# A change to a kernel

A Trainium2 kernel in Tile for eight cores. Each change is traced through the code before it is run; then its result is given, and at the end why.

## The inputs

From the reference program:

~~~python
D_MODEL = 1024
BATCH = 1
SEQ = 512
DEPTH = 2
N_A_LAYERS = DEPTH // 2
N_B_LAYERS = DEPTH - N_A_LAYERS
D_FF = 2816
EPS = 1e-6
NEG = -1e30
M_HEADS = 8
M_DV = D_MODEL // M_HEADS
M_DQK = M_DV // 2
M_CHUNK = 64
N_QH = 16
N_KVH = 4
HEAD_DIM = 64
CMP_BLOCK = 32
CMP_STRIDE = 16
CMP_HIDDEN = 256
SEL_BLOCK = 64
SEL_TOPK = 16
WINDOW = 512
Q_BLOCK = 64
FORCE_SCORE = 1e4
kernel_name = "yoco_mlstm_nsa_macaron"
_drawn_inputs = setup_float32
def setup_float32(seed: int = 0) -> dict:
    key = jax.random.key(0)
    k = jax.random.split(key, 20)
    f32 = jnp.float32
    def w(kk, shape, fan_in):
        return jax.random.normal(kk, shape, f32) * fan_in ** -0.5
    def gain(kk, shape):
        return 1.0 + 0.02 * jax.random.normal(kk, shape, f32)
    a_in = 2 * M_HEADS * M_DQK + M_HEADS * M_DV + 2 * M_HEADS + D_MODEL
    b_in = N_QH * HEAD_DIM + 3 * N_QH
    nb = jax.random.normal(k[6], (N_A_LAYERS, 2, M_HEADS), f32)
    return {
        "x": jax.random.normal(k[0], (BATCH, SEQ, D_MODEL), f32),
        "ffn_norm": gain(k[1], (DEPTH, 2, D_MODEL)),
        "ffn_w_in": w(k[2], (DEPTH, 2, D_MODEL, 2 * D_FF), D_MODEL),
        "ffn_w_out": w(k[3], (DEPTH, 2, D_FF, D_MODEL), D_FF),
        "mix_norm": gain(k[4], (DEPTH, D_MODEL)),
        "a_w_in": w(k[5], (N_A_LAYERS, D_MODEL, a_in), D_MODEL),
        "a_b_if": jnp.stack([-1.0 + 0.1 * nb[:, 0], 3.0 + 0.5 * nb[:, 1]], axis=1),
        "a_g_head": gain(k[7], (N_A_LAYERS, M_HEADS, M_DV)),
        "a_w_out": w(k[8], (N_A_LAYERS, M_HEADS * M_DV, D_MODEL), M_HEADS * M_DV),
        "kv_norm": gain(k[9], (D_MODEL,)),
        "kv_w": w(k[10], (D_MODEL, 6 * N_KVH * HEAD_DIM), D_MODEL),
        "cmp_pe": 0.02 * jax.random.normal(k[11], (2, CMP_BLOCK, HEAD_DIM), f32),
        "cmp_w1": w(k[12], (2, CMP_BLOCK * HEAD_DIM, CMP_HIDDEN), CMP_BLOCK * HEAD_DIM),
        "cmp_w2": w(k[13], (2, CMP_HIDDEN, HEAD_DIM), CMP_HIDDEN),
        "k_norm": gain(k[14], (3, HEAD_DIM)),
        "b_w_in": w(k[15], (N_B_LAYERS, D_MODEL, b_in), D_MODEL),
        "b_q_norm": gain(k[16], (N_B_LAYERS, HEAD_DIM)),
        "b_w_out": w(k[17], (N_B_LAYERS, N_QH * HEAD_DIM, D_MODEL), N_QH * HEAD_DIM),
    }
def setup_float32(seed=0):
    import zlib
    import numpy as np
    out = dict(_drawn_inputs(seed))
    spreads = {}
    factors = {'ffn_norm': 3.202,
     'a_g_head': 5.597,
     'kv_norm': 8.0,
     'cmp_pe': 8.0,
     'k_norm': 8.0,
     'b_q_norm': 8.0}
    for name, (base, spread) in spreads.items():
        noise = np.random.default_rng([zlib.crc32(name.encode()), seed]).standard_normal(out[name].shape)
        drawn = base * np.exp(spread * noise) if base else spread * noise
        out[name] = __import__('jax').numpy.asarray(drawn.astype(out[name].dtype))
    for name, factor in factors.items():
        out[name] = (out[name] * factor).astype(out[name].dtype)
    return out
def setup_inputs():
    return {k: jnp.asarray(v).astype(jnp.bfloat16) for k, v in setup_float32(0).items()}
~~~

## The kernel

This version passes the check below. Parts that the changes do not touch are left out, as marked.

~~~python
import ml_dtypes
import numpy as np
from contextlib import ExitStack
import concourse.bass as bass
from concourse import mybir
from concourse.kernels.custom_comms.mesh import tile_mesh_einops_device
F32 = mybir.dt.float32
F16 = mybir.dt.float16
BF = mybir.dt.bfloat16
I32 = mybir.dt.int32
AF = mybir.ActivationFunctionType
OP = mybir.AluOpType
AX = mybir.AxisListType
ET = mybir.EngineType
GROUPS = [list(range(8))]
C8 = ("core_a", "core_b", "hbm")
EPS = 1e-6
BIG = -1e30
# ... lines 19 to 24 stand in the diff
        "a_w_out": (None, C8, None),
        "b_w_out": (None, C8, None),
# ... lines 27 to 88 stand in the diff
    with ExitStack() as es:
        cp = es.enter_context(tc.tile_pool(name="const", bufs=1))
        wk = es.enter_context(tc.tile_pool(name="work", bufs=2))
        ps = es.enter_context(tc.tile_pool(name="psum", bufs=2, space=bass.MemoryType.PSUM))
        es.enter_context(tc.manual_schedule(engines={ET.PE, ET.Activation, ET.DVE, ET.SP}))
        def dump(name, ap):
            if DUMP is None or name not in DUMP:
                return
            d = nc.dram_tensor("dbg_" + name, list(ap.shape), ap.dtype)
# ... lines 98 to 126 stand in the diff
        for tt in range(2):
            dma(xin[0][:, tt, :], x[0, tt * 128 : tt * 128 + 128, :])
        idh = const(np.eye(128, dtype=np.float16), F16, "idh")
        idb = ct([128, 128], BF, "idb")
        fvr = ct([32, 128], BF, "fvr")
        dma(fvr[:], ins["ffn_norm"].rearrange("l j (a b) -> (l j a) b", b=128))
        vrow = ct([96, 128], BF, "vrow")
        V.memset(vrow[:], 0.0)
        wi = [[None, None], [None, None]]
        wo = [[None, None], [None, None]]
# ... lines 137 to 143 stand in the diff
                      src[:, n * q : n * q + n, bass.ds(pid * 352 + ab * 2816, 352)])
            wi[l][j] = w
        def load_wo(l, j, f):
            w = wt([128, 3, 1024], BF, "wo", bufs=2)
            f(w[:, 0:2, :], ins["ffn_w_out"][l, j, 0:256, :].rearrange("(a p) c -> p a c", p=128))
            f(w[0:96, 2, :], ins["ffn_w_out"][l, j, 256:352, :])
            wo[l][j] = w
        load_wi(0, 0, dma)
        for tt in range(2):
            dma(xin[1][:, tt, :], x[0, 256 + tt * 128 : 256 + tt * 128 + 128, :])
        key[0] = "ffn00"
        load_wo(0, 0, ld)
        key[0] = "vec"
# ... lines 157 to 163 left out
        key[0] = "own"
# ... lines 165 to 167 left out
        key[0] = "mlstm"
# ... lines 169 to 186 left out
        awo = wt([128, 1024], BF, "mo", bufs=1)
        ld(awo[:], ins["a_w_out"][0])
        key[0] = "ffn01"
        load_wi(0, 1, ld)
        load_wo(0, 1, ld)
        key[0] = "kv"
# ... lines 193 to 199 left out
        key[0] = "ffn10"
        load_wi(1, 0, ld)
        load_wo(1, 0, ld)
        key[0] = "cw"
        for i in range(2):
            src = ins["cmp_w1"][i].rearrange("(a p) c -> p a c", p=128)
# ... lines 206 to 208 left out
        key[0] = "attn"
# ... lines 210 to 212 left out
        for g in range(3):
            ld(wb[:, :, 128 + 2 * g : 130 + 2 * g], bwi[:, :, bass.ds(pid * 2 + 1024 + 16 * g, 2)])
        bwo = wt([128, 1024], BF, "mo", bufs=1)
        ld(bwo[:], ins["b_w_out"][0])
        tg_ = np.arange(512).reshape(4, 128).T
        ce = np.arange(31) * 16 + 31
        ok = ce[None, None, :] <= tg_[:, :, None]
        cm01 = const(ok.astype(np.float32), F32, "cm01", now=False)
        cmad = const(np.where(ok, 0.0, BIG).astype(np.float32), F32, "cmad", now=False)
# ... lines 222 to 243 stand in the diff
        V.memset(ones1[:], 1.0)
        negrow = ct([1, 128], F32, "negrow")
        V.memset(negrow[:], -1.0)
        onerow = ct([1, 128], BF, "onerow")
        V.memset(onerow[:], 1.0)
        epsr = ct([1, 256], F32, "epsr")
        V.memset(epsr[:], EPS)
        zrow = ct([1, 256], F32, "zrow")
        V.memset(zrow[:], 0.0)
        bsel = ct([128, 2], BF, "bsel")
# ... lines 254 to 277 left out
        class Act:
            def __init__(self, tile, gathered):
                self.t, self.g = tile, gathered
# ... lines 281 to 289 left out
        def gains():
            V.tensor_copy(idb[:], idh[:])
            vT = pt([128, 32], "tr", BF)
            T.transpose(vT[:], fvr[:], idb[0:32, 0:32])
            V.tensor_scalar(g38[:, 0:32], vT[:], 3.0 / 8, None, op0=OP.mult)
            V.tensor_copy(vec[:, 0:32], vT[:])
        def gains2():
            yield ("wait", "vec")
            vT = pt([128, 96], "tr", BF)
            T.transpose(vT[:], vrow[:], idb[0:96, 0:96])
            yield (0.05, 0.2)
# ... lines 301 to 307 stand in the diff
                junk = wt([128, 1024], BF, "s0xs", bufs=1)
                S.activation(junk[:], xin[X][:, tt, :], AF.Square, accum_out=ss[:, tt : tt + 1])
                yield (0, 1.05)
            x_ = wt([128, 2], F32, "s0x")
            V.tensor_scalar(x_[:], ss[:], 1.0 / 1024, EPS, op0=OP.mult, op1=OP.add)
            yield (0, 0.2)
            y = yield from rsq(x_[:], [128, 2])
            xT = wt([128, 8, 256], F16, "every", bufs=5)
# ... lines 316 to 323 stand in the diff
                    for d in range(4):
                        dd = q * 4 + d
# ... lines 326 to 336 left out
        hres = [ct([128, 8, 32], F32, f"h{X}") for X in range(2)]
        def own(X):
            p = pt([128, 8, 32], "tr", BF)
            for d in range(8):
                T.transpose(p[:, d, :], xown[X][:, d * 128 : d * 128 + 128], idb[0:32, 0:32])
            V.tensor_copy(hres[X][:], p[:])
        def project(X, ks, w, rhs, scale):
            part = wt([128, 8, 256], F16, "part")
            pv = part[:].rearrange("p s (d t) -> p d s t", t=32)
            nk = len(ks)
# ... lines 347 to 353 stand in the diff
            def evac(dp):
                q = ps_[dp][:].rearrange("p i (s t) -> p i s t", t=32)
                for i in range(2):
                    o = pv[:, 2 * dp + i]
                    if dp == 3 and i == 1 or dp == 1:
                        V.tensor_scalar(o, q[:, i], scale, None, op0=OP.mult)
                    else:
                        S.activation(o, q[:, i], AF.Copy, scale=scale)
            for dp in range(4):
                mms(dp, 0, nk)
                yield (0.262 * nk, 0)
# ... lines 365 to 375 stand in the diff
            s2 = wt([128, 2, 256], F16, "s2")
            V.tensor_tensor(s2[:], s1[:, 0:2, :], s1[:, 2:4, :], OP.add)
            yield (0, 0.46)
            return s2
        def accumulate(X, part):
            s2 = yield from exchange(X, part)
            h = hres[X][:].rearrange("p d t -> p (d t)")
# ... lines 383 to 387 left out
        def norm_gather(X, gcol):
            h = hres[X]
            sq = wt([128, 8, 32], BF, "sq")
            S.activation(sq[:], h[:], AF.Square)
            hg = wt([128, 8, 32], F32, "hg")
            if gcol is None:
                V.tensor_scalar(hg[:], h[:], 3.0 / 8, None, op0=OP.mult)
# ... lines 395 to 415 stand in the diff
            w = wi[l][j]
            hid = wt([128, 3, 256], F16, "hid")
            for m, M in enumerate(MS):
                ps_ = []
                for ab in range(2):
                    p = pt([128, 256], "pp")
                    for d in range(8):
                        c = ab * 352 + m * 128
                        T.matmul(a.like(p[:M]), lhsT=w[:, d, c : c + M], rhs=a.rhs(d), start=d == 0, stop=d == 7)
                    yield (1.05, 0)
                    ps_.append(p)
                    if ab == 0:
                        sl = wt([128, 256], F32, "sl")
                        if (l, j) == (1, 1):
                            th = wt([128, 256], F32, "th")
                            S.activation(th[:M], p[:M], AF.Tanh, scale=0.5)
# ... lines 432 to 441 stand in the diff
            yield (0, 0)
        def ffn(X, a, l, j):
            yield ("wait", f"ffn{l}{j}")
            hid = yield from hidden(X, a, l, j)
            w2 = wo[l][j]
            part = yield from project(X, MS, lambda n, d: w2[: MS[n], n, d * 128 : d * 128 + 128],
                                      lambda n: hid[: MS[n], n, :], 0.25 if (l, j) == (1, 1) else 0.5)
            return part
# ... lines 450 to 456 left out
        awg = awo[:].bitcast(F16)
        def fold_awo():
            yield ("wait", "mlstm")
# ... lines 460 to 466 stand in the diff
                V.tensor_copy(bf32[:, 0:1], bi[:, 0:1])
                V.tensor_scalar(bf32[:, 1:2], bi[:, 1:2], -1.0, None, op0=OP.mult)
            p1 = pt([128, 256], "pp")
# ... lines 470 to 472 left out
            p4 = pt([128, 256], "pp")
# ... lines 474 to 486 left out
            V.tensor_tensor_scan(frow[X][:], sp_[:], zrow[:], 0.0 if X == 0 else frow[0][:, 255:256], OP.add, OP.add)
            ur = wt([1, 256], F32, "gu")
            V.tensor_tensor(ur[:], li[:], frow[X][:], OP.add)
            sg = wt([128, 256], F32, "sg")
            S.activation(sg[:], p4[:], AF.Tanh, scale=0.5)
            yield (1.05, 0.2)
            S.activation(kT[:, X * 256 : X * 256 + 256], p2[0:64, :], AF.Copy)
            p3 = pt([128, 256], "pp")
# ... lines 495 to 502 stand in the diff
            yield (0, 0.4)
            tv = pt([128, 2, 128], "tr", F16)
# ... lines 505 to 510 left out
            cols = pt([128, 4], "tr")
# ... lines 512 to 524 left out
            V.tensor_copy(uc[:, 2 * X : 2 * X + 2], cols[:, 0:2])
            yield (0.8, 0.2)
            WT = []
            for s in range(2 * X + 2):
                if s < 2 * X:
                    src, lo = nm[:], 0
                elif s == 2 * X:
                    src, lo = nd[:, 0:2, :].rearrange("p a b -> p (a b)"), 0
# ... lines 533 to 539 stand in the diff
                yield (0.13, 0.25)
                W = wt([128, 256], F16, "W", bufs=4)
                V.tensor_tensor(W[:, lo:], E[:, :n], sp[:, :n], OP.mult)
                WT.append(W)
# ... lines 544 to 550 stand in the diff
                    T.matmul(num[:, tt, 0:129], lhsT=WT[s][:, tt * 128 : tt * 128 + 128], rhs=v1[:, s, :], start=s == 0, stop=s == ti)
            yield (0.3 + 0.3 * X, 0.2)
            ssc = wt([128, 2], F32, "ssc")
            for tt in range(2):
                jk = wt([128, 128], BF, "jk")
                S.activation(jk[:], num[:, tt, 0:128], AF.Square, accum_out=ssc[:, tt : tt + 1])
            t1 = wt([128, 2], F32, "mt1")
            V.scalar_tensor_tensor(t1[:], num[:, :, 128], -1.0, fl[:], OP.mult, OP.max)
            yield (0, 0.2)
            mx = wt([128, 2], F32, "mx")
# ... lines 561 to 582 left out
            part = yield from project(X, (128,), lambda n, d: awg[:, d * 128 : d * 128 + 128], lambda n: hT[:], 0.5)
# ... lines 584 to 591 left out
        kcT = ct([66, 32], F16, "kcT")
# ... lines 593 to 604 left out
        pb = ct([128, 2, 2], F32, "pb")
        def prepare():
            yield ("wait", "mlstm")
            gbp = pt([128, 64], "tr")
            T.matmul(gbp[:], lhsT=onerow[:], rhs=small[:], start=True, stop=True)
            yield (0.05, 0.2)
            V.tensor_scalar(gB[:], gbp[:], 3.0 / 16, None, op0=OP.mult)
            V.tensor_copy(sel[:, bass.ds(pidv * 32, 32)], idh[0:32, 0:32])
            yield (0, 0.2)
        def fold_kv():
            yield ("wait", "kv")
            for d in range(8):
                V.tensor_scalar(wkv[:, d, :], wkvb[:, d, :], vec[:, 48 + d : 49 + d], None, op0=OP.mult)
                yield (0, 0.6)
        def fold_wi():
            yield ("wait", "ffn10")
            wi2 = wi[1][0][:].bitcast(F16)
            for d in range(8):
# ... lines 623 to 629 stand in the diff
            for i in range(2):
                for ht in range(2):
                    for jj in range(16):
                        T.matmul(p[:, i, ht : ht + 1], lhsT=cw1[i][:, jj, ht * 128 : ht * 128 + 128],
# ... lines 634 to 640 stand in the diff
            S.activation(sq[:], raw[:], AF.Square)
            qg = wt([128, 256], F32, "hnqg")
            S.activation(qg[:], raw[:], AF.Copy, scale=g38[:, gcol : gcol + 1])
# ... lines 644 to 651 stand in the diff
            V.tensor_scalar(yb[:], bc(y[:], [128, 4, 64], 2), scale, None, op0=OP.mult)
            yield (0, 0.4)
            pb_ = pt([128, 256], "tr")
# ... lines 655 to 660 left out
        NCS = (15, 31)
        def kvstage(X, a):
# ... lines 663 to 668 left out
            S.activation(vT_[:], pv[:], AF.Copy)
            pk = pt([128, 256], "pp")
            for d in range(8):
                T.matmul(a.like(pk[:]), lhsT=wkv[:, d, 128:256], rhs=a.rhs(d), start=d == 0, stop=d == 7)
            yield (1.05, 0)
# ... lines 674 to 680 stand in the diff
                S.activation(kc2[i][0:64, t0 : t0 + 256], p[i * 64 : i * 64 + 64, :], AF.Copy)
                V.tensor_copy(kc2[i][64:128, t0 - 1 + lo : t0 + 255], p[i * 64 : i * 64 + 64, lo:])
            tv = pt([128, 2, 128], "tr", F16)
            for tt in range(2):
                T.transpose(tv[:, tt, :], vT_[:, tt * 128 : tt * 128 + 128], idh[:])
# ... lines 686 to 692 stand in the diff
            for i in range(2):
                ph = pt([128, 2, 16], "tr")
                n = N - c0
# ... lines 696 to 721 left out
            y = yield from rsq(x_[:N], [N, 1])
            kcn = wt([32, 64], F16, "kcn")
            V.scalar_tensor_tensor(kcn[:N], pk[:N, 0, :], y[:], gB[:N, :], OP.mult, OP.mult)
            for h in range(2):
                S.activation(vblk[h * 32 : h * 32 + N, h * 64 : h * 64 + 64], pk[:N, 1, :], AF.Copy, scale=0.5)
            yield (0, 0.4)
            tp = pt([64, 32], "tr", F16)
            T.transpose(tp[:, :N], kcn[:N], idh[:N, :N])
# ... lines 730 to 736 stand in the diff
            for d in range(8):
                T.matmul(a.like(pq[:]), lhsT=wb[:, d, 0:128], rhs=a.rhs(d), start=d == 0, stop=d == 7)
            yield (1.05, 0)
            pg = pt([128, 256], "pp")
            for d in range(8):
                T.matmul(a.like(pg[0:6]), lhsT=wb[:, d, 128:134], rhs=a.rhs(d), start=d == 0, stop=d == 7)
            qh = [wt([66, 256], F16, f"qh{h}") for h in range(2)]
# ... lines 744 to 749 left out
            yield ("wait", ("kvh", X))
            N = NCS[X]
            for h in range(2):
                for br in range(2):
                    for tt in range(2):
                        W = (2 * X + tt + 1) * 128
                        p = pt([128, 512], "pp")
                        T.matmul(p[:, :W], lhsT=qh[h][:, tt * 128 : tt * 128 + 128], rhs=kbr[br][:, :W], start=True, stop=False)
                        T.matmul(p[:, W - 128 : W], lhsT=idb[:], rhs=mts[:], start=False, stop=True)
# ... lines 759 to 770 stand in the diff
                for tt in range(2):
                    T.transpose(tp[:, tt * 128 : tt * 128 + 128], mpad[h][:, tt, :], idh[:])
                S.activation(qh[h][64:66, :], tp[64:66, :], AF.Copy)
                yield (0.1, 0.1)
            sm = wt([128, 2, 2, 32], F32, "csm")
            for tt in range(2):
                V.tensor_tensor(sm[:, tt, :, :N], sc[:, tt, :, :N], bc(cmad[:, 2 * X + tt, :N], [128, 2, N], 1), OP.add)
# ... lines 778 to 815 left out
            V.tensor_scalar(gq[:], tg[:], 1.0, 0.5, op0=OP.add, op1=OP.mult)
            tp = pt([128, 256], "tr", F16)
# ... lines 818 to 821 left out
            yield (0.2, 0.3)
# ... lines 823 to 829 stand in the diff
                        for j in range(ti + 1):
                            P, o = PT[h, br, j]
                            T.matmul(po[:, c : c + 65], lhsT=P[:, o + tt * 128 : o + tt * 128 + 128], rhs=vv[:, j, br, :], start=j == 0, stop=j == ti)
                T.matmul(po[:, 260:388], lhsT=pcT[:, tt * 128 : tt * 128 + 128], rhs=vblk[:], start=True, stop=True)
                yield (0.14 * (ti + 1) + 0.1, 0.2)
                p4 = po[:, 0:260].rearrange("p (c e) -> p c e", e=65)
# ... lines 836 to 855 left out
            part = yield from project(X, (128,), lambda n, d: bwo[:, d * 128 : d * 128 + 128], lambda n: oT[:], 1.0)
# ... lines 857 to 859 left out
        hown = [ct([32, 1024], F16, f"hown{X}") for X in range(2)]
        def place(X):
            for g in range(2):
                p = pt([32, 512], "tr")
                for d in range(4):
                    T.transpose(p[:, d * 128 : d * 128 + 128], hres[X][:, g * 4 + d, :], idf[:])
# ... lines 866 to 872 stand in the diff
            w2 = wo[1][1]
            yield ("wait", ("hown", X))
# ... lines 875 to 881 stand in the diff
                            T.matmul(p[:], lhsT=sel[:, tt * 128 : tt * 128 + 128], rhs=hown[X][:, c * 512 : c * 512 + 512], start=False, stop=False)
                    yield (1.05, 0)
                    o = part[:, 4 * c : 4 * c + 4, tt * 128 : tt * 128 + 128]
                    q = p[:].rearrange("p (s f) -> p s f", f=128)
                    V.tensor_scalar(o[:, 0:2], q[:, 0:2], 0.25, None, op0=OP.mult)
                    S.activation(o[:, 2:4], q[:, 2:4], AF.Copy, scale=0.25)
            yield (0, 0.6)
            s2 = yield from exchange(X, part)
            mine = wt([128, 256], BF, "fmine")
# ... lines 891 to 952 stand in the diff
~~~

## The check

Each version is built for the chip and then run in the instruction-level simulator with its race detector on. The run must end, and the outputs must be finite and agree with the reference within bounds. A version can fail by a data race, a semaphore race, a deadlock, NaN or inf, wrong values, a read of memory that it has not written, or a refusal by the build. The simulator fills memory that was never written with NaN and refuses most reads of bytes that still belong to an earlier tile. Tile gives a tile its slot at its first write; tiles of one tag take their slots in the order in which the code first writes them, while other ready work may be reordered; a deadlock over slots is found when the kernel is built.

## Change 1, to the kernel above

~~~diff
--- before.py
+++ after.py
@@ -19,6 +19,7 @@
 MAGIC = float(0x5F3759DF)
 DUMP = None
 DBG = False
+LOG = []
 def input_shard_spec():
     return {
         "ffn_w_out": (None, None, C8, None),
@@ -27,62 +28,248 @@
         "a_g_head": (None, C8, None),
         "a_b_if": (None, None, C8),
     }
-class Recorder:
-    def __init__(self, engine, last):
-        self._e, self._l = engine, last
+TABLES = {"Silu": (18,), "Tanh": (0, 18), "Exp": (0,), "Softplus": (1,)}
+ORDER_A = 14.0
+class Op:
+    __slots__ = ("eng", "emit", "cost", "func", "mode", "cols", "rd", "wr", "deps", "succ", "tail", "tiles", "bias", "idx", "start", "end", "tag")
+def region(ap):
+    if not isinstance(ap.offset, int):
+        return ap.tensor.name, 0, 128, 0, 1 << 30
+    pat = [tuple(p) for p in ap.ap]
+    ps = pat[0][0]
+    p0, f0 = (ap.offset // ps, ap.offset % ps) if ps else (0, ap.offset)
+    return ap.tensor.name, p0, p0 + pat[0][1], f0, f0 + 1 + sum(abs(st) * (n - 1) for st, n in pat[1:])
+def overlaps(a, b):
+    return a[1] < b[2] and b[1] < a[2] and a[3] < b[4] and b[3] < a[4]
+class Planner:
+    TICK = 3.413
+    def __init__(self):
+        self.ops = []
+        self.bias = 0.0
+        self.slot = {}
+        self.caps = {}
+        self.names = set()
+    def tile(self, name, tag, cap):
+        self.names.add(name)
+        self.slot[name] = tag
+        self.caps[tag] = cap
+    def add(self, eng, emit, cost, rd, wr, func=None, mode=None, cols=0, tag=""):
+        o = Op()
+        o.eng, o.emit, o.cost, o.func, o.mode, o.cols, o.tag = eng, emit, cost, func, mode, cols, tag
+        o.rd, o.wr = [region(a) for a in rd], [region(a) for a in wr]
+        o.tiles = {r[0] for r in o.rd + o.wr if r[0] in self.slot}
+        o.bias, o.idx, o.deps, o.succ, o.tail, o.start = self.bias, len(self.ops), set(), [], 0.0, None
+        self.ops.append(o)
+    @staticmethod
+    def lat(a, b):
+        if a.eng == b.eng:
+            return 0.12 if a.eng == "dve" else 0.0
+        return 0.2
+    def link(self):
+        wrs, rds, group = {}, {}, {}
+        for o in self.ops:
+            if o.eng == "pe":
+                t = o.wr[0][0]
+                if t in group:
+                    o.deps.add(group[t])
+                group[t] = o
+            for r in o.rd:
+                for w, q in wrs.get(r[0], ()):
+                    if overlaps(r, q):
+                        o.deps.add(w)
+                rds.setdefault(r[0], []).append((o, r))
+            for r in o.wr:
+                for w, q in wrs.get(r[0], ()):
+                    if overlaps(r, q):
+                        o.deps.add(w)
+                for w, q in rds.get(r[0], ()):
+                    if overlaps(r, q) and w is not o:
+                        o.deps.add(w)
+                same = lambda q: q[1] >= r[1] and q[2] <= r[2] and q[3] >= r[3] and q[4] <= r[4]
+                wrs[r[0]] = [(w, q) for w, q in wrs.get(r[0], ()) if not same(q)] + [(o, r)]
+                rds[r[0]] = [(w, q) for w, q in rds.get(r[0], ()) if not same(q)]
+            o.deps.discard(o)
+        for o in self.ops:
+            for d in o.deps:
+                d.succ.append(o)
+        for o in reversed(self.ops):
+            o.tail = o.cost + max((self.lat(o, q) + q.tail for q in o.succ), default=0.0)
+    def rate(self, cols, t):
+        k = int(t // self.TICK)
+        if cols.get(k - 1, 0) < 3060:
+            return 1.2e3
+        return 1.95e3 if cols.get(k - 2, 0) >= 3060 else 2.4e3
+    def schedule(self, dummy):
+        import heapq
+        self.link()
+        ops = self.ops
+        users = {}
+        for o in ops:
+            for t in o.tiles:
+                users[t] = users.get(t, 0) + 1
+        slots = {tag: [0.0] * n for tag, n in self.caps.items()}
+        gang = {}
+        for o in ops:
+            for r in o.wr:
+                if o.eng == "pe" and self.slot.get(r[0]) == "tr":
+                    gang.setdefault(r[0], set()).add(o)
+        for t, w in gang.items():
+            gang[t] = {d for o in w for d in o.deps if d not in w and t not in d.tiles}
+        held, last_use = set(), {}
+        left = {o: len(o.deps) for o in ops}
+        ready = {e: [] for e in ("pe", "act", "dve", "dma", "coll")}
+        rt = {}
+        def release(o):
+            rt[o] = max((d.end + self.lat(d, o) for d in o.deps), default=0.0)
+            ready[o.eng].append(o)
+        for o in ops:
+            if not left[o]:
+                release(o)
+        free = {e: 0.0 for e in ready}
+        free["pe"] = 0.5
+        cols, table, mode = {}, 0, None
+        out, done, ends = [], 0, []
+        while done < len(ops):
+            best = None
+            for e, cand in ready.items():
+                pick = None
+                for o in cand:
+                    s = max(free[e], rt[o])
+                    if e == "coll":
+                        s = max(s, free["dma"] - 0.45)
+                    if e == "dma" and len(ends) >= 3:
+                        s = max(s, ends[-3] if o.cols else 0.0)
+                    need = [self.slot[t] for t in o.tiles if t not in held]
+                    ok = all(d.start is not None for t in o.tiles if t not in held for d in gang.get(t, ()))
+                    for tag in need if ok else ():
+                        sl = slots[tag]
+                        if len(sl) < need.count(tag):
+                            ok = False
+                            break
+                        s = max(s, sorted(sl)[need.count(tag) - 1])
+                    if not ok:
+                        continue
+                    pen = 0.0
+                    if o.func in TABLES and table not in TABLES[o.func]:
+                        pen = 0.6
+                    k = (s + pen, -(o.tail + o.bias))
+                    if pick is None:
+                        pick = (k, o, s)
+                    else:
+                        w = 0.06 if e != "act" else 0.12
+                        if k[0] < pick[0][0] - w or (k[0] <= pick[0][0] + w and k[1] < pick[0][1]):
+                            pick = (k, o, s)
+                if pick and (best is None or pick[2] < best[2]):
+                    best = pick
+            if best is None:
+                stuck = {e: [(o.tag, sorted(o.tiles), o.idx) for o in c[:6]] for e, c in ready.items() if c}
+                for t in held:
+                    if self.slot[t] in ("tr", "pp", "qh0") and users[t]:
+                        print(t, [(q.tag, q.start is not None, [(d.tag, d.idx, sorted(d.tiles)) for d in q.deps if d.start is None][:4]) for q in ops if t in q.tiles][-6:])
+                raise RuntimeError(f"slots: {stuck} free {({k: len(v) for k, v in slots.items()})}")
+            _, o, s = best
+            e = o.eng
+            if e == "pe":
+                while dummy and s - free["pe"] > 0.45:
+                    t = free["pe"]
+                    c = 512 / self.rate(cols, t)
+                    cols[int((t + c) // self.TICK)] = cols.get(int((t + c) // self.TICK), 0) + 512
+                    out.append((t, -1, dummy))
+                    free["pe"] = t + c + 0.12
+                s = max(s, free["pe"])
+            for t in o.tiles:
+                if t not in held:
+                    sl = slots[self.slot[t]]
+                    sl.sort()
+                    s = max(s, sl.pop(0))
+                    held.add(t)
+            if e == "pe":
+                c = max(0.026, o.cols / self.rate(cols, s) + 0.002)
+                if o.mode != mode:
+                    c += 0.06
+                mode = o.mode
+                end = s + c
+                k = int(end // self.TICK)
+                cols[k] = cols.get(k, 0) + o.cols * o.mode[0] / 128
+                free["pe"] = end
+            elif e == "act":
+                c = o.cost
+                if o.func in TABLES and table not in TABLES[o.func]:
+                    table = {"Silu": 18, "Softplus": 1}.get(o.func, 0)
+                    s += 1.28
+                end = s + c
+                free["act"] = end
+            elif e == "dve":
+                end = s + o.cost
+                free["dve"] = end
+            elif e == "dma":
+                busy = o.cost - 2.0
+                free["dma"] = s + busy
+                end = s + o.cost
+                if o.cols:
+                    ends.append(end)
+            else:
+                d0 = max(s + 0.45, free["dma"])
+                free["dma"] = d0 + 1.46
+                end = d0 + 1.46 + 0.25
+                free["coll"] = end
+            o.start, o.end = s, end
+            ready[e].remove(o)
+            out.append((s, o.idx, o))
+            done += 1
+            for t in o.tiles:
+                users[t] -= 1
+                last_use[t] = max(last_use.get(t, 0.0), end)
+                if not users[t]:
+                    slots[self.slot[t]].append(last_use[t] + 0.2)
+            for q in o.succ:
+                left[q] -= 1
+                if not left[q]:
+                    release(q)
+        self.length = max(o.end for o in ops)
+        out.sort(key=lambda x: (x[0], x[1]))
+        return out
+class Engine:
+    def __init__(self, engine, name, plan):
+        self._e, self._n, self._p = engine, name, plan
     def __getattr__(self, name):
         f = getattr(self._e, name)
         def call(*a, **k):
-            r = f(*a, **k)
-            self._l[0] = r
-            return r
+            aps = [x for x in list(a[1:]) + [v for q, v in k.items() if q != "accum_out"] if hasattr(x, "tensor")]
+            wr = [a[0]] + ([k["accum_out"]] if "accum_out" in k else [])
+            n = int(np.prod(a[0].shape[1:]))
+            kw = {}
+            if self._n == "pe":
+                src = k["lhsT"] if name == "matmul" else a[1]
+                m = int(np.prod(src.shape[1:]))
+                if name != "matmul":
+                    n = src.shape[0]
+                up = lambda v: 32 if v <= 32 else 64 if v <= 64 else 128
+                fp32 = src.dtype == F32
+                kw = {"mode": (up(src.shape[0]), up(m)), "cols": n * (4 if fp32 else 1)}
+                cost = max(0.026, n * (4 if fp32 else 1) / 1.95e3)
+            elif self._n == "act":
+                n = int(np.prod(a[1].shape[1:]))
+                cost = 0.045 + n * 0.00087 + (0.1 if "accum_out" in k else 0)
+                kw = {"func": a[2].name}
+            else:
+                if name == "tensor_reduce":
+                    n = int(np.prod(a[1].shape[1:]))
+                half = name != "memset" and a[0].dtype in (F16, BF) and getattr(a[1], "dtype", None) in (F16, BF)
+                w = 2.0 if name == "tensor_tensor_scan" else 0.5 if half or name == "memset" else 1.0
+                cost = 0.066 + n * 0.00104 * w
+            self._p.add(self._n, lambda: f(*a, **k), cost, aps, wr, tag=name + str(tuple(a[0].shape)), **kw)
         return call
-class Merge:
-    def __init__(self):
-        self.pe = 0.0
-        self.now = 0.0
-        self.run = []
-        self.parked = {}
-        self.flags = {}
-        self.n = 0
-    def spawn(self, gen, t=None, prio=0):
-        self.n += 1
-        self.run.append([self.now if t is None else t, prio, self.n, gen])
-    def set(self, key, lat=0.0):
-        self.flags[key] = self.now + lat
-        for e in self.parked.pop(key, []):
-            e[0] = max(e[0], self.now + lat)
-            self.run.append(e)
-    def clear(self, key):
-        self.flags.pop(key, None)
-    def fill(self):
-        pass
-    def go(self):
-        while self.run:
-            e = min(self.run, key=lambda e: (e[0], e[1], e[2]))
-            self.now = e[0]
-            try:
-                y = next(e[3])
-            except StopIteration:
-                self.run.remove(e)
-                continue
-            if y[0] == "wait":
-                if y[1] in self.flags:
-                    e[0] = max(e[0], self.flags[y[1]])
-                else:
-                    self.run.remove(e)
-                    self.parked.setdefault(y[1], []).append(e)
-                continue
-            pe, lat = y
-            start = max(e[0], self.pe) if pe else e[0]
-            if pe:
-                self.pe = start + pe
-            e[0] = start + pe + lat
-        assert not self.parked, self.parked
+def drain(gen):
+    while True:
+        try:
+            next(gen)
+        except StopIteration as e:
+            return e.value
 def kernel(tc, ins, outs):
     nc = tc.nc
-    last = [None]
-    V, S, T = Recorder(nc.vector, last), Recorder(nc.scalar, last), Recorder(nc.tensor, last)
+    mg = Planner()
+    V, S, T = Engine(nc.vector, "dve", mg), Engine(nc.scalar, "act", mg), Engine(nc.tensor, "pe", mg)
     out = outs[0]
     pid = nc.sync.partition_id()
     pidv = nc.vector.partition_id()
@@ -98,29 +285,30 @@
             nc.sync.dma_start(out=d[tuple(slice(None) for _ in ap.shape)], in_=ap)
         def ct(shape, dt, name):
             return cp.tile(shape, dt, name=name)
+        def tname(t):
+            return t[:].tensor.name
         def wt(shape, dt, tag, bufs=None):
-            return wk.tile(shape, dt, name=tag, tag=tag, **({"bufs": bufs} if bufs else {}))
-        PB = {"pp": 3, "po": 2, "tr": 2, "nn": 1}
+            t = wk.tile(shape, dt, name=tag, tag=tag, **({"bufs": bufs} if bufs else {}))
+            mg.tile(tname(t), tag, bufs or 2)
+            return t
+        PB = {"pp": 5, "tr": 2, "dm": 1}
         def pt(shape, tag, dt=F32):
             t = ps.tile(shape, dt, name=tag, tag=tag, bufs=PB[tag])
-            if DBG: import sys; print("ALLOC", tag, t.name, sys._getframe(1).f_code.co_name, round(mg.now, 2))
+            mg.tile(tname(t), tag, PB[tag])
             return t
         def dma(o, i):
-            return nc.sync.dma_start(out=o, in_=i)
+            n = int(np.prod(o.shape)) * 2
+            rd = [i] if i.tensor.name in mg.names else []
+            wr = [] if rd else [o]
+            mg.add("dma", lambda: nc.sync.dma_start(out=o, in_=i), 2.0 + max(n / 360e3, 0.03), rd, wr, cols=n > 40000, tag="dma")
+        ld = dma
+        key = [None]
         def const(arr, dt, name, now=True):
             t = ct(list(arr.shape), dt, name)
             d = nc.inline_tensor(arr, name="c_" + name)
             src = d[:, :] if arr.ndim == 2 else d[:, :, :]
-            if now:
-                dma(t[:], src)
-            else:
-                ld(t[:], src)
+            dma(t[:], src)
             return t
-        mg = Merge()
-        loads = []
-        key = [None]
-        def ld(o, i):
-            loads.append((o, i, key[0]))
         bfn = ml_dtypes.bfloat16
         x = ins["x"]
         xin = [wt([128, 2, 1024], BF, "every", bufs=5) for h in range(2)]
@@ -137,7 +325,7 @@
         def load_wi(l, j, f):
             w = wt([128, 8, 704], BF, "wi", bufs=2)
             src = ins["ffn_w_in"][l, j].rearrange("(a p) c -> p a c", p=128)
-            n = 4 if f is dma else 2
+            n = 2
             for q in range(8 // n):
                 for ab in range(2):
                     f(w[:, n * q : n * q + n, ab * 352 : ab * 352 + 352],
@@ -222,22 +410,6 @@
         key[0] = "ffn11"
         load_wi(1, 1, ld)
         load_wo(1, 1, ld)
-        loaded = {}
-        def loader():
-            hist = []
-            dep = mybir.DependencyInfo(mybir.DependencyClass.Sync, mybir.DependencyReason.DATA)
-            for n_, (o, i, k_) in enumerate(loads):
-                r = dma(o, i)
-                n = int(np.prod(o.shape))
-                if n > 20000:
-                    if last[0] is not None:
-                        tc.add_manual_dep(r.ins, last[0].ins.name, dep, reason="pace")
-                    if len(hist) >= 3:
-                        tc.add_manual_dep(r.ins, hist[-3].ins.name, dep, reason="pace")
-                    hist.append(r)
-                if n_ + 1 == len(loads) or loads[n_ + 1][2] != k_:
-                    mg.set(k_, 2.5)
-                yield (0, max(0.1, n * 2 / 360e3 * 1.4))
         onesd = ct([128, 128], BF, "onesd")
         V.memset(onesd[:], 1.0 / 1024)
         ones1 = ct([1, 128], F32, "ones1")
@@ -301,7 +473,6 @@
             V.tensor_scalar(g38[:, 32:59], vT[:, 0:27], 3.0 / 8, None, op0=OP.mult)
             V.tensor_copy(vec[:, 32:59], vT[:, 0:27])
             V.tensor_copy(peT[:], vT[:, 64:96])
-            mg.set("gains")
         def stage0(X):
             ss = wt([128, 2], F32, "s0ss")
             for tt in range(2):
@@ -316,8 +487,6 @@
             for tt in range(2):
                 dg = wt([128, 128], F16, "s0dg")
                 V.tensor_scalar(dg[:], idh[:], y[:, tt : tt + 1], None, op0=OP.mult)
-                if X == 0 and tt == 0:
-                    gains()
                 yield (0, 0.3)
                 for q in range(2):
                     p = pt([128, 4, 128], "pp")
@@ -347,7 +516,7 @@
             ps_ = {}
             def mms(dp, k0, k1):
                 if dp not in ps_:
-                    ps_[dp] = pt([128, 2, 256], "po")
+                    ps_[dp] = pt([128, 2, 256], "pp")
                 for i in range(2):
                     for n in range(k0, k1):
                         T.matmul(ps_[dp][:, i, :], lhsT=w(n, dp * 2 + i), rhs=rhs(n), start=n == 0, stop=n == nk - 1)
@@ -365,11 +534,12 @@
                 evac(dp)
             yield (0, 0.6)
             return part
+        def collective(X, o, i, **word):
+            mg.add("coll", lambda: tile_mesh_einops_device(tc, o[:], i, replica_groups=GROUPS, stream=X, **word), 2.2, [i], [o[:]], tag="coll")
         def exchange(X, part):
             recv = wt([128, 8, 256], F16, "recv")
-            if DBG: print("PLAN", X, "A2A", round(mg.now, 1))
-            tile_mesh_einops_device(tc, recv[:], part[:], rearrange="R p S f -> S p R f", replica_groups=GROUPS, stream=X)
-            yield (0, 2.6)
+            collective(X, recv, part[:], rearrange="R p S f -> S p R f")
+            yield (0, 1)
             s1 = wt([128, 4, 256], F16, "s1")
             V.tensor_tensor(s1[:], recv[:, 0:4, :], recv[:, 4:8, :], OP.add)
             yield (0, 0.73)
@@ -395,21 +565,18 @@
             else:
                 V.tensor_tensor(hg[:], h[:], bc(gain(gcol), [128, 8, 32], 2), OP.mult)
             yield (0, 0.5)
-            p = pt([128, 32], "nn")
-            T.matmul(p[:], lhsT=ones1[:], rhs=epsr[:, 0:32], start=True, stop=False)
-            for d in range(8):
-                T.matmul(p[:], lhsT=onesd[:], rhs=sq[:, d, :], start=False, stop=d == 7)
+            p = pt([128, 32], "tr")
+            for d in range(8):
+                T.matmul(p[:], lhsT=onesd[:], rhs=sq[:, d, :], start=d == 0, stop=False)
+            T.matmul(p[:], lhsT=ones1[:], rhs=epsr[:, 0:32], start=False, stop=True)
             yield (0.25, 0.2)
             y = yield from rsq(p[:], [128, 32])
             mine = wt([128, 8, 32], F16, "mine")
             V.tensor_tensor(mine[:], hg[:], bc(y[:], [128, 8, 32], 1), OP.mult)
             yield (0, 0.45)
             every = wt([128, 8, 256], F16, "every", bufs=5)
-            tile_mesh_einops_device(
-                tc, every[:], mine[:].rearrange("p d t -> p (d t)"), repeat="R p f -> S p R f",
-                replica_groups=GROUPS, stream=X,
-            )
-            yield (0, 2.6)
+            collective(X, every, mine[:].rearrange("p d t -> p (d t)"), repeat="R p f -> S p R f")
+            yield (0, 1)
             return Act(every, True)
         MS = (128, 128, 96)
         def hidden(X, a, l, j):
@@ -432,10 +599,7 @@
                             V.scalar_tensor_tensor(sl[:M], th[:M], 1.0, p[:M], OP.add, OP.mult)
                         else:
                             S.activation(sl[:M], p[:M], AF.Silu)
-                if m < 2:
-                    mg.spawn(mult(hid[:M, m, :], sl[:M], ps_[1][:M]), mg.now + 0.2)
-            yield (0, 0.2)
-            yield from mult(hid[:M, m, :], sl[:M], ps_[1][:M])
+                yield from mult(hid[:M, m, :], sl[:M], ps_[1][:M])
             return hid
         def mult(o, a, b):
             V.tensor_tensor(o, a, b, OP.mult)
@@ -460,7 +624,6 @@
             yield ("wait", "gains")
             V.tensor_scalar(awg[:], awo[:], g38[:, 56:57], None, op0=OP.mult)
             yield (0, 0)
-            mg.set("awo")
         def mlstm(X, a):
             yield ("wait", "awo")
             if X == 0:
@@ -495,8 +658,6 @@
             for d in range(8):
                 T.matmul(a.like(p3[:]), lhsT=wm[:, d, 192:320], rhs=a.rhs(d), start=d == 0, stop=d == 7)
             V.tensor_tensor_scan(mrow[X][:], ur[:], zrow[:], 0.0 if X == 0 else mrow[0][:, 255:256], OP.max, OP.max)
-            if X == 0:
-                mg.set("mstate")
             yield (1.05, 0.2)
             vT_ = wt([128, 256], F16, "vTm")
             S.activation(vT_[:], p3[:], AF.Copy)
@@ -533,7 +694,7 @@
                 else:
                     src, lo = nd[:, 2, :], 128
                 n = 256 - lo
-                sp = pt([128, 256], "po")
+                sp = pt([128, 256], "pp")
                 T.matmul(sp[:, :n], lhsT=kT[:, s * 128 : s * 128 + 128], rhs=qT[:, lo:], start=True, stop=True)
                 E = wt([128, 256], F32, "E")
                 S.activation(E[:, :n], src, AF.Exp, bias=uc[:, s : s + 1])
@@ -544,7 +705,7 @@
             fl = wt([128, 2], F32, "flo")
             S.activation(fl[:], cols[:, 2:4], AF.Exp, scale=-1.0)
             yield (0, 0.4)
-            num = pt([128, 2, 130], "po")
+            num = pt([128, 2, 130], "pp")
             for tt in range(2):
                 ti = 2 * X + tt
                 for s in range(ti + 1):
@@ -623,7 +784,6 @@
                 V.tensor_scalar(wi2[:, d, :], wi[1][0][:, d, :], vec[:, 16 + d : 17 + d], None, op0=OP.mult)
                 yield (0, 0.6)
             wi[1][0] = wi2
-            mg.set("folded")
         def pe_bias():
             yield ("wait", "cw")
             p = pt([128, 2, 2], "tr")
@@ -634,7 +794,6 @@
                                  rhs=peT[:, i * 16 + jj : i * 16 + jj + 1], start=jj == 0, stop=jj == 15)
             yield (1.7, 0.2)
             V.tensor_copy(pb[:], p[:])
-            mg.set("pb")
             yield (0, 0)
         def headnorm(raw, gcol, outs_, scale):
             sq = wt([128, 256], BF, "hnsq")
@@ -644,8 +803,8 @@
             yield (0, 0.5)
             ss = pt([128, 2, 2], "tr")
             for tt in range(2):
-                T.matmul(ss[:, tt, :], lhsT=ones1[:], rhs=epsr[:, 0:2], start=True, stop=False)
-                T.matmul(ss[:, tt, :], lhsT=sq[:, tt * 128 : tt * 128 + 128], rhs=bsel[:], start=False, stop=True)
+                T.matmul(ss[:, tt, :], lhsT=sq[:, tt * 128 : tt * 128 + 128], rhs=bsel[:], start=True, stop=False)
+                T.matmul(ss[:, tt, :], lhsT=ones1[:], rhs=epsr[:, 0:2], start=False, stop=True)
             yield (0.1, 0.2)
             y = yield from rsq(ss[:].rearrange("p a b -> p (a b)"), [128, 4])
             yb = wt([128, 4, 64], F16, "hnyb")
@@ -674,7 +833,6 @@
             p = pt([128, 256], "pp")
             for d in range(8):
                 T.matmul(a.like(p[:]), lhsT=wkv[:, d, 0:128], rhs=a.rhs(d), start=d == 0, stop=d == 7)
-            mg.set(("kvproj", X))
             yield (1.05, 0.2)
             lo = 1 - X
             for i in range(2):
@@ -686,7 +844,6 @@
             yield (0.1, 0.2)
             S.activation(vv[:, 2 * X : 2 * X + 2, :, 0:64], tv[:].rearrange("p a (b c) -> p a b c", c=64), AF.Copy)
             yield from headnorm(pk, 58, [ksel[0:64, t0 : t0 + 256], kwin[0:64, t0 : t0 + 256]], 1.0)
-            mg.set(("kvh", X))
             N = NCS[X]
             yield ("wait", "pb")
             c0 = 0 if X == 0 else 15
@@ -730,7 +887,6 @@
             yield (0.05, 0.2)
             V.tensor_copy(kcT[0:64, :N], tp[:, :N])
             yield (0, 0.2)
-            mg.set(("kv", X))
         def attn(X, a):
             yield ("wait", "attn")
             pq = pt([128, 256], "pp")
@@ -759,12 +915,11 @@
                         yield (W / 1950 + 0.07, 0)
                         V.tensor_reduce(mpad[h][:, tt, 64 + br : 65 + br], p[:, :W], AX.X, OP.max, negate=True)
                         yield (0, 0.1)
-                mg.set(("mx", X, h))
             yield ("wait", ("kv", X))
             sc = pt([128, 2, 2, 32], "tr")
             for tt in range(2):
                 for h in range(2):
-                    T.matmul(sc[:, tt, h, :N], lhsT=qh[h][:, tt * 128 : tt * 128 + 128], rhs=kcT[:, :N], start=True, stop=True)
+                    T.matmul(sc[:, tt, h, :N], lhsT=qh[h][0:64, tt * 128 : tt * 128 + 128], rhs=kcT[0:64, :N], start=True, stop=True)
             yield (0.1, 0.2)
             for h in range(2):
                 tp = pt([128, 256], "tr", F16)
@@ -823,7 +978,7 @@
             oT = wt([128, 256], F16, "oT")
             for tt in range(2):
                 ti = 2 * X + tt
-                po = pt([128, 400], "po")
+                po = pt([128, 400], "pp")
                 for br in range(2):
                     for h in range(2):
                         c = (br * 2 + h) * 65
@@ -866,7 +1021,6 @@
                 yield (0.3, 0.2)
                 S.activation(hown[X][:, g * 512 : g * 512 + 512], p[:], AF.Copy, scale=4.0)
                 yield (0, 0.3)
-            mg.set(("hown", X))
         def final(X, a):
             yield ("wait", "ffn11")
             hid = yield from hidden(X, a, 1, 1)
@@ -875,7 +1029,7 @@
             part = wt([128, 8, 256], F16, "part")
             for tt in range(2):
                 for c in range(2):
-                    p = pt([128, 512], "po")
+                    p = pt([128, 512], "pp")
                     for n, M in enumerate(MS):
                         T.matmul(p[:], lhsT=hid[:M, n, tt * 128 : tt * 128 + 128], rhs=w2[:M, n, c * 512 : c * 512 + 512], start=n == 0, stop=n == 2)
                         if n == 0:
@@ -891,62 +1045,68 @@
             V.tensor_tensor(mine[:], s2[:, 0, :], s2[:, 1, :], OP.add)
             yield (0, 0.4)
             every = wt([128, 8, 256], BF, "every", bufs=5)
-            tile_mesh_einops_device(tc, every[:], mine[:], repeat="R p f -> S p R f", replica_groups=GROUPS, stream=X)
-            yield (0, 2.6)
+            collective(X, every, mine[:], repeat="R p f -> S p R f")
+            yield (0, 1)
             for tt in range(2):
                 dma(out[0, X * 256 + tt * 128 : X * 256 + tt * 128 + 128, :].rearrange("p (r c) -> p r c", c=128),
                     every[:, :, tt * 128 : tt * 128 + 128])
             yield (0, 0)
-        def run_pe(X, n, g):
-            yield ("wait", ("pe", X, n))
-            r = yield from g
-            mg.set(("pe", 1, n) if X == 0 else ("pe", 0, n + 1))
-            return r
         def stream(X):
             a = yield from stage0(X)
-            part = yield from run_pe(X, 0, ffn(X, a, 0, 0))
-            yield ("wait", "own")
-            yield ("wait", "gains")
+            part = yield from ffn(X, a, 0, 0)
             own(X)
             yield from accumulate(X, part)
-            dump(f"h1_{X}", hres[X][:])
             a = yield from norm_gather(X, 32)
-            if X == 1:
-                yield ("wait", "mstate")
+            yield "stage"
             part = yield from mlstm(X, a)
             yield from accumulate(X, part)
-            dump(f"h2_{X}", hres[X][:])
             a = yield from norm_gather(X, 8)
-            part = yield from run_pe(X, 1, ffn(X, a, 0, 1))
+            yield "stage"
+            part = yield from ffn(X, a, 0, 1)
             yield from accumulate(X, part)
-            dump(f"h3_{X}", hres[X][:])
             a = yield from norm_gather(X, None)
-            yield ("wait", "folded")
-            def both():
-                p_ = yield from ffn(X, a, 1, 0)
-                if X == 1:
-                    yield ("wait", ("kv", 0))
-                mg.spawn(kvstage(X, a))
-                yield ("wait", ("kvproj", X))
-                return p_
-            part = yield from run_pe(X, 2, both())
+            yield "stage"
+            part = yield from ffn(X, a, 1, 0)
+            yield from kvstage(X, a)
             yield from accumulate(X, part)
-            dump(f"h4_{X}", hres[X][:])
             a = yield from norm_gather(X, 40)
+            yield "stage"
             part = yield from attn(X, a)
             yield from accumulate(X, part)
-            dump(f"h5_{X}", hres[X][:])
-            mg.spawn(place(X), mg.now + 3.5)
+            yield from place(X)
             a = yield from norm_gather(X, 24)
-            yield from run_pe(X, 3, final(X, a))
-        mg.set(("pe", 0, 0))
-        mg.spawn(stream(0), 2.7)
-        mg.spawn(stream(1), 9.6)
-        mg.spawn(loader(), 8.0)
-        mg.spawn(prepare(), 24.0)
-        mg.spawn(gains2(), 12.0)
-        mg.spawn(fold_awo(), 14.0)
-        mg.spawn(fold_kv(), 40.0)
-        mg.spawn(fold_wi(), 48.0)
-        mg.spawn(pe_bias(), 50.0)
-        mg.go()
+            yield "stage"
+            yield from final(X, a)
+        gains()
+        for g in (gains2(), prepare(), fold_awo(), fold_kv(), fold_wi(), pe_bias()):
+            drain(g)
+        gens = [stream(0), stream(1)]
+        for stage in range(6):
+            for X in range(2):
+                mg.bias = ORDER_A * (1 - X)
+                for y in gens[X]:
+                    if y == "stage":
+                        break
+        dm = pt([128, 512], "dm")
+        junk = ct([128, 512], BF, "junk")
+        nc.vector.memset(junk[:], 0.0)
+        def dummy():
+            return nc.tensor.matmul(dm[:], lhsT=junk[:, 0:128], rhs=junk[:], start=True, stop=True)
+        latest, hist = None, []
+        dep = mybir.DependencyInfo(mybir.DependencyClass.Sync, mybir.DependencyReason.DATA)
+        for t, n, o in mg.schedule(dummy):
+            if n < 0:
+                o()
+                continue
+            r = o.emit()
+            if o.eng == "dma" and o.wr and o.cols:
+                if latest is not None and t > 5:
+                    tc.add_manual_dep(r.ins, latest.ins.name, dep, reason="pace")
+                if len(hist) >= 3:
+                    tc.add_manual_dep(r.ins, hist[-3].ins.name, dep, reason="pace")
+                hist.append(r)
+            elif r is not None and o.eng in ("pe", "act", "dve"):
+                latest = r
+                LOG.append((r.ins.name, o.eng, o.tag, (o.start, o.end), ()))
+        if DBG:
+            print("PLAN length", round(mg.length, 1), [(round(o.start, 1)) for o in mg.ops if o.eng == "coll"])
~~~

### Trace

1. Hunks in order.
- Header: `Recorder`/`Merge` give way to `Op`, `region`, `Planner`, `Engine`, `drain`. Every V, S, T call is recorded, then emitted by a list schedule.
- Pools: `PB` goes from pp 3, po 2, tr 2, nn 1 to pp 5, tr 2, dm 1; `wt`/`pt` register names and caps.
- Loads: `ld = dma`, recorded; `loader`, its queue and flags go; `load_wi` uses n = 2 always.
- `gains()` leaves stage0; all `mg.set` lines go; "po" becomes "pp"; "nn" becomes "tr".
- Collectives are recorded through `collective`.
- `norm_gather` and `headnorm` put the eps matmul last.
- `hidden` multiplies inline; the `sc` matmul takes rows 0:64.
- Driver: six stages of two streams, `junk` (SBUF), `dm` (PSUM), pacing deps.

2. PSUM space. Each tag slot is one 2 KiB bank. Old total 3+2+2+1 = 8; new 5+2+1 = 8. Largest tiles: `pt([128, 2, 256], "pp")` is 512 × 4 = 2048 B, `[128, 512]` is 2048 B, `[32, 512]` on "tr" is 2048 B, `po` is 1600 B. `junk` adds 512 × 2 = 1 KiB of SBUF; growth is small. An unseen `pt(..., "po")` in an omitted line would be a KeyError, but all printed ones are renamed.

3. Removed waits. Is any read left without its producer? Flags named "gains", "awo", "mstate", "folded", "pb", "kv", "kvh", "hown" are no longer set; the remaining `yield ("wait", ...)` lines are discarded by `drain` and by the stage loop. What counts is recording order. `gains()` comes first (writes `idb`, `g38[:, 0:32]`, `vec[:, 0:32]`), then gains2 (`g38[:, 32:59]`, `vec[:, 32:59]`, `peT`), prepare, fold_awo (reads `g38[:, 56:57]`, written by gains2), fold_kv (`vec[:, 48 + d]`), fold_wi (`vec[:, 16 + d]`), pe_bias (`peT`, `cw1`). All DMA loads were recorded before these. Each consumer follows its producer.

4. Stage loop. `stream` yields "stage" five times, so `range(6)` exhausts it. A `break` out of `for y in gens[X]` does not close the generator, because `gens` still holds it. Trip 0 records stage0, ffn00 and the gather of X = 0, then X = 1; trip 3 records ffn10 and kvstage of 0, then of 1; trip 5 records `final`. `frow[0]` and `mrow[0]` are written in trip 1 before X = 1 reads column 255.

5. Question: kvstage(1) is recorded in trip 3, before attn(0) in trip 4. Does attn(0) read changed `kcT`? X = 0 writes columns 0:15; X = 1 writes `kcT[0:64, :31]`. attn(0) reads `:N` with N = 15. `kcn[:N]` for N = 31 normalises all rows of `pk`; rows 0 to 14 are the same blocks of tokens, provided the omitted lines keep the first 15 hidden columns, as `c0 = 0 if X == 0 else 15` with `N - c0` new columns indicates. The old code allowed that order too, since kvstage(1) waited for ("kv", 0) but not for attn(0). For `kbr`, attn(0) reads at most W = 256 columns, all from X = 0.

6. Dependency recording. `aps` takes every positional AP after the first and every keyword AP except accum_out; `bias=uc[...]`, `scale=g38[...]`, lhsT and rhs are all covered. `wr` is a[0] plus accum_out. `region` is a bounding box, so strided patterns only add edges; a register offset (`sel[:, bass.ds(...)]`) becomes the whole tensor. Pruning drops old writers contained in a new box, but the new op already depends on them, so order carries over transitively. In-place reads appear both in `rds` and `wrs`; `w is not o` and `discard(o)` remove self edges. Closed.

7. Accumulation order. Could reordering split a start matmul from its group? In `link`, each PE op depends on `group[t]`, the previous PE op on that tile, so all matmuls of a tile stay in recorded order. In `project`, i = 0 ends before i = 1 starts in the same bank; by the Trainium skill's PSUM page a new first matmul clears only bits, so i = 0's finished data stays. An ACT evacuation of `q[:, 0]` may be planned while PE writes i = 1 in that bank; the region boxes do not overlap. Emission still goes through Tile, which serializes two engines on one bank within a tensor, so no collision follows.

8. The eps matmuls. norm_gather: d = 0 starts, d = 1..7 accumulate, the fp32 `ones1` × `epsr[:, 0:32]` ends with stop=True. headnorm: per tt, sq starts and eps ends, on columns `ss[:, tt, :]`. The sums are unchanged apart from rounding. Both columns' groups are consecutive, so neither is open when the other starts.

9. `sc` with rows 0:64. It formerly read 66 rows, while `qh[h][64:66]` later receives the negated maxima. The new operands are 64 partitions from partition 0, equal on both sides, legal. Dropping the last two rows changes the value only if both factors were nonzero there; the bias rows belong to the selected and window keys, and the lines that fill `kcT[64:66]` are left out. The compressed part has its own max handling in `sm`, so no loss shows. It also removes the ordering against the `qh[h][64:66]` write, which is harmless as the bytes are disjoint.

10. wi has 2 slots and four tiles, the first load of each ready at time zero. Equal start times pick the longest tail: wi[0][0] first. A third tile finds `len(sl) < 1` and is skipped until `users[t]` reaches 0, then starts at last_use + 0.2. `out.sort` by start therefore emits every old access before the new first write. The same holds for "mo" with one slot (awo, then bwo). `wi2` and `awg` are bitcasts; `users` is right if a bitcast keeps the tensor's name, which the printed lines do not show.

11. Can emission itself form a cycle? Each op starts no earlier than its predecessors' ends, all costs are positive, and ACT's 1.28 is added before start is stored. Pacing deps point at `latest` or `hist[-3]`, both already emitted. Every edge goes backwards in emission order, so in-order queues cannot lock. A planner dead end would raise `RuntimeError("slots: ...")`; `gang` withholds a "tr" slot until the tile's outer inputs have started, which targets that. The whole schedule cannot be formed by hand.

12. Dummy matmuls. `junk` is zeroed by the direct `nc.vector.memset` before the emission loop; `dm` has its own bank, is never read, and only PE writes it. No NaN, no collision.

13. Collectives. `i` is read and `o[:]` written in the plan; each stream's A2A feeds `hres` (in `final`, `mine`), which feeds its gather, so one stream has one collective at a time, as before. Output DMAs: `every` is in `mg.names`, so they are recorded as reads after the gather. Lambdas bind function locals, so no late binding.

14. Weighing. No printed line gives a certain fault. What remains is possible only: a slot dead end in the planner, or a call in an omitted line that `Engine` mis-reads. The riskiest new access is a wi/wo load reusing a slot; `slots[self.slot[t]].append(last_use[t] + 0.2)` after the last user closes it. The forecast is a pass.

Verdict before the run: it passes the check (chance of passing: 69 in 100).

### Result

The version passed the check.

## Why change 1 passed

A near version read memory that it had not written, or went out of bounds:

~~~text
concourse.bass_interp.WorkerFailure: Worker process crashed during simulation: 1 (exit code 1), 2 (exit code 1), 3 (exit code 1), 5 (exit code 1), 6 (exit code 1), 7 (exit code 1)
Worker 1 raised RuntimeError: Attempt to read data for sbuf tensor g38_150 (id: 47) accessed memory that's uninitialized
(The other workers' errors are in this exception's `raised`, and on stderr.)
~~~

From that version to this one:

~~~diff
--- before.py
+++ after.py
@@ -488,6 +488,4 @@
                 dg = wt([128, 128], F16, "s0dg")
                 V.tensor_scalar(dg[:], idh[:], y[:, tt : tt + 1], None, op0=OP.mult)
-                if X == 0 and tt == 0:
-                    gains()
                 yield (0, 0.3)
                 for q in range(2):
@@ -1080,6 +1078,8 @@
             yield "stage"
             yield from final(X, a)
+        gains()
+        for g in (gains2(), prepare(), fold_awo(), fold_kv(), fold_wi(), pe_bias()):
+            drain(g)
         gens = [stream(0), stream(1)]
-        started = False
         for stage in range(6):
             for X in range(2):
@@ -1088,8 +1088,4 @@
                     if y == "stage":
                         break
-            if stage == 0:
-                mg.bias = 0.0
-                for g in (gains2(), prepare(), fold_awo(), fold_kv(), fold_wi(), pe_bias()):
-                    drain(g)
         dm = pt([128, 512], "dm")
         junk = ct([128, 512], BF, "junk")
~~~

The recorder derives order only from ops already in its list. In `link`, a read gains a dependency on writers found in `wrs`, which holds earlier ops alone; a writer recorded after its reader gets the reverse edge, through `rds`. With the waits inert, recording order is therefore the program's meaning. This rule comes from the code.

The weakest place is the gain table. `norm_gather(X, 32)` runs in stage 0 and uses `gain(gcol)`; columns from 32 up are written only by gains2, `V.tensor_scalar(g38[:, 32:59], vT[:, 0:27], ...)`. This version records `gains()` and then `for g in (gains2(), prepare(), fold_awo(), ...): drain(g)` before `gens = [stream(0), stream(1)]`, so the write precedes every reader.

The near version called `gains()` inside stage0 and drained gains2 under `if stage == 0:` after both streams' first stage. A stage 0 read of the table was then recorded before columns 32:59 had a writer, was emitted first, and met unwritten bytes: "sbuf tensor g38_150 ... uninitialized". The message names the tensor, not the reader; the gather's read from column 32 is the likely one, and no more than likely because the body of `gain` is left out.

On a chip. No chip run of this version is shown, and a pass in the simulator leaves that open.

The trace in hindsight. The forecast was right. Step 3 decided it: recording order replaces the flags, and gains2 stands before every consumer. Step 6 supplies the dependency rule.

Step 4 holds on a recount: five yields of "stage" make six segments, which `range(6)` exhausts. Step 2's 3+2+2+1 = 8 and 5+2+1 = 8 hold, as do 2048 B and 1600 B.

Steps 5, 9 and 10 rested partly on left-out lines (`kcT`'s last rows, the hidden columns, the bitcast's name), and step 11 left the plan's completion unformed. The pass settles for this build that no planner dead end occurs and that no left-out call is mis-recorded with visible effect.

To carry over. When waits are replaced by dependencies inferred from recorded reads and writes, check for each table that its writer is recorded before its first reader, helper generators included.
